# A change to a kernel

A Trainium2 kernel in Tile. Each change is traced through the code before it is run; then its result is given, and at the end why.

## The inputs

From the reference program:

~~~python
D_MODEL = 1024
BATCH = 1
SEQ = 512
DEPTH = 1
DEC_BATCH = 8
DEC_SEQ = 4
PAST_LEN = 4096
PAGE_SIZE = 128
HEAD_A = 64
D_A = D_MODEL
N_HEADS_A = D_A // HEAD_A
D_DECAY_LORA = max(32, round(1.8 * D_MODEL ** 0.5 / 32) * 32)
D_AAA_LORA = max(32, round(1.8 * D_MODEL ** 0.5 / 32) * 32)
D_GATE_LORA = max(32, round(0.6 * D_MODEL ** 0.8 / 32) * 32)
GN_EPS = 64e-5
D_B = D_MODEL
CHUNK = 128
N_GROUPS_B = 8
GROUP_B = D_B // N_GROUPS_B
D_FF = 4 * D_MODEL
D_PLE = 256
N_IN = 3 * D_A + 2 * D_B + 2 * D_MODEL
EPS = 1e-6
kernel_name = "rwkv7_chunk_gmlp_hybrid_step"
_drawn_inputs = setup_inputs
def setup_inputs(seed: int = 0) -> dict:
    key = jax.random.key(seed)
    ks = iter(jax.random.split(key, 40))
    nrm = lambda shape, s: s * jax.random.normal(next(ks), shape, jnp.float32)
    uni = lambda shape, lo, hi: jax.random.uniform(next(ks), shape, jnp.float32, lo, hi)
    L, D = DEPTH, D_MODEL
    return {
        "x_prompt": nrm((BATCH, SEQ, D), 1.0),
        "x_sample": nrm((DEC_BATCH, DEC_SEQ, D), 1.0),
        "state_wkv": nrm((L, DEC_BATCH, N_HEADS_A, HEAD_A, HEAD_A), 0.5),
        "state_shift": nrm((L, DEC_BATCH, D), 1.0),
        "p_prompt": nrm((L, BATCH, SEQ, D_PLE), 1.0),
        "p_sample": nrm((L, DEC_BATCH, DEC_SEQ, D_PLE), 1.0),
        "mix_pre_g": 1.0 + nrm((L, D), 0.05),
        "mix_post_g": 1.0 + nrm((L, D), 0.05),
        "ffn_pre_g": 1.0 + nrm((L, D), 0.05),
        "ffn_post_g": 1.0 + nrm((L, D), 0.05),
        "w_in": nrm((L, D, N_IN), D ** -0.5),
        "mu_rkv": uni((L, 3 * D_A), 0.0, 1.0),
        "mu_wag": uni((L, 3, D), 0.0, 1.0),
        "w0": uni((L, D_A), -3.0, 1.0),
        "w1": nrm((L, D, D_DECAY_LORA), D ** -0.5),
        "w2": nrm((L, D_DECAY_LORA, D_A), 0.1 * D_DECAY_LORA ** -0.5),
        "a0": nrm((L, D_A), 0.5),
        "a1": nrm((L, D, D_AAA_LORA), D ** -0.5),
        "a2": nrm((L, D_AAA_LORA, D_A), 0.3 * D_AAA_LORA ** -0.5),
        "g1": nrm((L, D, D_GATE_LORA), D ** -0.5),
        "g2": nrm((L, D_GATE_LORA, D_A), D_GATE_LORA ** -0.5),
        "k_k": 0.85 + nrm((L, D_A), 0.05),
        "k_a": 1.0 + nrm((L, D_A), 0.05),
        "r_k": nrm((L, N_HEADS_A, HEAD_A), 0.1),
        "lnx_g": 1.0 + nrm((L, D_A), 0.05),
        "lnx_b": nrm((L, D_A), 0.02),
        "vn_g": 1.0 + nrm((L, D_B), 0.05),
        "vn_b": nrm((L, D_B), 0.02),
        "w_s": nrm((L, N_GROUPS_B, CHUNK, CHUNK), 0.5 * CHUNK ** -0.5),
        "b_s": 1.0 + nrm((L, N_GROUPS_B, CHUNK), 0.1),
        "w_out": nrm((L, D, D), D ** -0.5),
        "w_up": nrm((L, D, D_FF), D ** -0.5),
        "w_down": nrm((L, D_FF, D), D_FF ** -0.5),
        "w_pe": nrm((L, D_PLE, D), D_PLE ** -0.5),
        "w_pg": nrm((L, D, D), D ** -0.5),
    }
def setup_inputs(seed=0):
    import zlib
    import numpy as np
    out = dict(_drawn_inputs(seed))
    spreads = {}
    factors = {'w1': 5.821, 'w2': 5.867, 'k_k': 3.183, 'lnx_b': 6.438, 'vn_b': 3.118}
    for name, (base, spread) in spreads.items():
        noise = np.random.default_rng([zlib.crc32(name.encode()), seed]).standard_normal(out[name].shape)
        drawn = base * np.exp(spread * noise) if base else spread * noise
        out[name] = __import__('jax').numpy.asarray(drawn.astype(out[name].dtype))
    for name, factor in factors.items():
        out[name] = (out[name] * factor).astype(out[name].dtype)
    return out
~~~

## The kernel

This version passes the check below. Parts that the changes do not touch are left out, as marked.

~~~python
import ml_dtypes
import numpy as np
import concourse.bass as bass
import concourse.bacc as bacc
import concourse.tile as tile
from concourse import mybir
from concourse.bass_utils import run_bass_kernel_spmd
F32 = mybir.dt.float32
I32 = mybir.dt.int32
F32R = mybir.dt.float32r
BF16 = mybir.dt.bfloat16
AF = mybir.ActivationFunctionType
ALU = mybir.AluOpType
PSUM = bass.MemoryType.PSUM
DRAM = bass.MemoryType.DRAM
D = 1024
KT = D // 128
NP = 512
NB, NS = 8, 4
TS = NB * NS
NT = TS + NP
NX = NB + NT
DFF = 4096
GATES = {2: (0,), 3: (1,), 4: (2,), 5: (3,), 6: (4,), 7: (5,), 8: (6, 7)}
KAPPA = float(0.5 * np.exp(-0.5))
_VEC = ["mu_r", "mu_k", "mu_v", "mu_w", "mu_a", "mu_g", "w0", "a0", "k_k", "k_a", "r_k",
        "lnx_g", "lnx_b", "vn_g", "vn_b", "mix_pre_g", "mix_post_g", "ffn_pre_g", "ffn_post_g"]
_CST = ["ident", "mask0", "mask1", "masks", "maskb", "ones"]
SA, SB = (0, 288), (288, 544)
XA, XB = (8, 296), (296, 552)
# ... lines 31 to 58 left out
def _tiles(w):
    k, n = w.shape
    return np.ascontiguousarray(w.reshape(k // 128, 128, n // 128, 128).transpose(2, 1, 0, 3))
# ... lines 62 to 75 left out
    a["win"] = _tiles(f["w_in"][0])
    w1, a1, g1 = f["w1"][0], f["a1"][0], f["g1"][0]
# ... lines 78 to 88 left out
    ws = f["w_s"][0]
# ... lines 90 to 93 left out
    bs = f["b_s"][0]
# ... lines 95 to 108 left out
_OUT = {"y": (KT, 128, NT), "wkvp": (8, 128, 64), "shift": (128, KT, 9), "wkvs": (8, 128, NB, 64), "cv": (TS, D)}
def _unlayout(r):
    y = r["y"].reshape(D, NT)
    ys = np.ascontiguousarray(y[:, :TS].reshape(D, NS, NB).transpose(2, 1, 0))
    yp = np.ascontiguousarray(y[:, TS:].T)[None]
    wp = np.ascontiguousarray(r["wkvp"].reshape(16, 64, 64).transpose(0, 2, 1))[None, None]
    sh = r["shift"].transpose(2, 1, 0).reshape(9, D)
    ws = np.ascontiguousarray(r["wkvs"].reshape(16, 64, NB, 64).transpose(2, 0, 3, 1))[None]
    cv = np.ascontiguousarray(r["cv"].reshape(NS, NB, D).transpose(1, 0, 2))[None]
    return (yp, ys, wp, np.ascontiguousarray(sh[8:9])[None], ws, np.ascontiguousarray(sh[:8])[None], cv)
def _program(tc, a, o):
    nc = tc.nc
    act, dve, pe, sp, gp = nc.scalar, nc.vector, nc.tensor, nc.sync, nc.gpsimd
    from contextlib import ExitStack
    top = ExitStack()
    cpool = top.enter_context(tc.tile_pool(name="cst", bufs=1))
    hlp = top.enter_context(tc.tile_pool(name="hl", bufs=2 * KT))
    wp = top.enter_context(tc.tile_pool(name="wts", bufs=2))
    ps = top.enter_context(tc.tile_pool(name="ps", bufs=1, space=PSUM))
    def pd(tag):
        return ps.tile([128, 512], F32, name="ps_" + tag, tag=tag, bufs={"d": 2, "s": 2}.get(tag, 1))
    cst = cpool.tile([128, len(_CST), 128], F32, name="cst")
    C = {n: cst[:, j, :] for j, n in enumerate(_CST)}
    vec = cpool.tile([128, len(_VEC), KT], F32, name="vec")
    act.dma_start(out=vec, in_=a["vec"])
    V = {n: vec[:, j, :] for j, n in enumerate(_VEC)}
    der = cpool.tile([128, 10, KT], F32, name="der")
    for j, (n, src, m, c) in enumerate([
            ("om_r", "mu_r", -1.0, 1.0), ("om_k", "mu_k", -1.0, 1.0), ("om_v", "mu_v", -1.0, 1.0),
            ("om_w", "mu_w", -1.0, 1.0), ("om_a", "mu_a", -1.0, 1.0), ("om_g", "mu_g", -1.0, 1.0),
            ("hka", "k_a", 0.5, 0.0), ("omhka", "k_a", -0.5, 1.0), ("w0h", "w0", 0.5, 0.0), ("a0h", "a0", 0.5, 0.0)]):
        V[n] = der[:, j, :]
        dve.tensor_scalar(out=V[n], in0=V[src], scalar1=m, scalar2=c, op0=ALU.mult, op1=ALU.add)
    scanm = cpool.tile([128, 520], BF16, name="scanm")
    act.dma_start(out=scanm, in_=a["scanm"])
    selt = cpool.tile([4, 128], F32R, name="selt")
    blk = cpool.tile([128, 128], F32R, name="blk")
    selw = cpool.tile([128, 2], F32R, name="selw")
# ... lines 147 to 149 left out
    eps = cpool.tile([128, 4], F32, name="eps")
    dve.memset(eps[:, 0:1], 1e-6)
    dve.memset(eps[:, 1:2], 64e-5)
    dve.memset(eps[:, 2:3], 0.0)
    def vcol(n, k):
        return V[n][:, k:k + 1]
    def wsplit(raw, tag, bufs):
        hi = wp.tile(list(raw.shape), F32R, name="w_hi", tag=tag + "hi", bufs=bufs)
        lo = wp.tile(list(raw.shape), F32R, name="w_lo", tag=tag + "lo", bufs=bufs)
        act.copy(out=hi, in_=raw)
        dve.tensor_tensor(out=lo, in0=raw, in1=hi, op=ALU.subtract)
        return hi, lo
    def wload(src, tag="w", kt=KT, bufs=4, scaled=(), k0=0):
        out = ([], [])
        for j in range(0, kt, 4):
            n = min(4, kt - j)
            raw = wp.tile([128, n, 128], F32, name="w_raw", tag=tag + "raw", bufs=2)
            sp.dma_start(out=raw, in_=src[:, j:j + n])
            for c0, c1, v in scaled:
                dve.tensor_tensor(out=raw[:, :, c0:c1], in0=raw[:, :, c0:c1],
                                  in1=V[v][:, k0 + j:k0 + j + n].unsqueeze(2).broadcast_to([128, n, c1 - c0]), op=ALU.mult)
            for q, t in enumerate(wsplit(raw, tag, bufs)):
                out[q].extend(t[:, i] for i in range(n))
        return out
    def dense(out, w, x, cols, ks=range(KT), k0=0, start=True, stop=True):
        ks = list(ks)
        for n, k in enumerate(ks):
            for j, (wi, xi) in enumerate(((0, 0), (0, 1), (1, 0))):
                pe.matmul(out, lhsT=w[wi][k - k0], rhs=x[xi][k][:, cols[0]:cols[1]],
                          start=start and n == 0 and j == 0, stop=stop and n == len(ks) - 1 and j == 2)
    def several(srcs, x, cols, done):
        tags = iter(("d", "d", "b", "s", "s", "m") if len(srcs) > 1 else ("d", "d"))
        p = [[pd(next(tags)) for _ in cols] for _ in srcs]
        for k0 in range(0, KT, 4):
            for src, halves in zip(srcs, p):
                w = wload(src[:, k0:k0 + 4], kt=4)
                for h, c in zip(halves, cols):
                    dense(h[:, 0:c[1] - c[0]], w, x, c, ks=range(k0, k0 + 4), k0=k0, start=k0 == 0, stop=k0 == 4)
        for j, halves in enumerate(p):
            done(j, halves)
    WIN = [(0, 32), (32, 160), (160, 288), (288, 416), (416, 544)]
    def spread(pool, st, tag):
        out = pool.tile([128, NT], F32, name="spread", tag=tag)
        for c0, c1 in (SA, SB):
            p = pd("s")
            for w, (w0, w1) in enumerate(WIN):
                if c0 <= w0 < c1:
                    n = w1 - w0
                    pe.matmul(p[:, w0 - c0:w1 - c0], lhsT=st[0:n, w:w + 1].broadcast_to([n, 128]), rhs=C["ident"][0:n, 0:n],
                              start=True, stop=True)
            act.copy(out=out[:, c0:c1], in_=p[:, 0:c1 - c0])
        return out
    def rsqrt(pool, x, shape, c1, op0, c2, op1, tag):
        y, s, t = (pool.tile(list(shape), F32, name=n, tag=tag + n) for n in ("rq_y", "rq_s", "rq_t"))
        dve.tensor_scalar(out=s, in0=x, scalar1=c1, scalar2=c2, op0=op0, op1=op1)
        dve.tensor_scalar(out=t.bitcast(I32), in0=s.bitcast(I32), scalar1=1, scalar2=None, op0=ALU.logical_shift_right)
        dve.tensor_scalar(out=y.bitcast(I32), in0=t.bitcast(I32), scalar1=-1.0, scalar2=float(0x5F3759DF), op0=ALU.mult,
                          op1=ALU.add)
        for _ in range(3):
            dve.tensor_tensor(out=t, in0=y, in1=y, op=ALU.mult)
            dve.scalar_tensor_tensor(out=t, in0=t, scalar=-0.5, in1=s, op0=ALU.mult, op1=ALU.mult)
            dve.scalar_tensor_tensor(out=y, in0=t, scalar=1.5, in1=y, op0=ALU.add, op1=ALU.mult)
        return y
    def chan_rstd(pool, sumsq, tag):
        p = pd("s")
        dve.memset(p[:, 0:5], 1.0)
        for w, (w0, w1) in enumerate(WIN):
            pe.matmul(p[0:w1 - w0, w:w + 1], lhsT=sumsq[:, w0:w1], rhs=C["ones"][:, 0:1], start=True, stop=True)
        r, s, t = (pool.tile([128, 5], F32, name=n, tag=tag + n) for n in ("cr_r", "cr_s", "cr_t"))
        act.activation(out=r, in_=p[:, 0:5], func=AF.Sqrt, scale=1.0 / D, bias=eps[:, 0:1])
        dve.tensor_scalar(out=s, in0=p[:, 0:5], scalar1=1.0 / D, scalar2=1e-6, op0=ALU.mult, op1=ALU.add)
        dve.reciprocal(out=r, in_=r)
        dve.tensor_tensor(out=t, in0=r, in1=r, op=ALU.mult)
        dve.scalar_tensor_tensor(out=t, in0=t, scalar=-0.5, in1=s, op0=ALU.mult, op1=ALU.mult)
        dve.scalar_tensor_tensor(out=r, in0=t, scalar=1.5, in1=r, op0=ALU.add, op1=ALU.mult)
        return spread(pool, r, tag + "b")
    xh = [hlp.tile([128, NX], F32R, name="xh", tag="hl") for _ in range(KT)]
    xl = [hlp.tile([128, NX], F32R, name="xl", tag="hl") for _ in range(KT)]
    X = (xh, xl)
    with tc.tile_pool(name="p0", bufs=1) as p0:
        xt = p0.tile([128, KT, NX], F32, name="xt")
        acc = p0.tile([128, NT], F32, name="acc0")
        for k in range(KT):
            sp.dma_start(out=xt[:, k], in_=a["xt"][:, k])
            if k == KT - 1:
                sp.dma_start(out=cst, in_=a["cst"])
            sq = acc if k == 0 else p0.tile([128, NT], F32, name="sq0", tag="sq0", bufs=3)
            act.activation(out=sq, in_=xt[:, k, 8:], func=AF.Square)
            if k:
                dve.tensor_tensor(out=acc, in0=acc, in1=sq, op=ALU.add)
        rb = chan_rstd(p0, acc, "r0")
        so = p0.tile([128, KT, 9], F32, name="so")
        for k in range(KT):
            act.copy(out=xh[k][:, 0:8], in_=xt[:, k, 0:8])
            dve.tensor_tensor(out=xl[k][:, 0:8], in0=xt[:, k, 0:8], in1=xh[k][:, 0:8], op=ALU.subtract)
            dve.scalar_tensor_tensor(out=xt[:, k, 8:], in0=xt[:, k, 8:], scalar=vcol("mix_pre_g", k), in1=rb,
                                     op0=ALU.mult, op1=ALU.mult)
            act.copy(out=xh[k][:, 8:], in_=xt[:, k, 8:])
            dve.tensor_tensor(out=xl[k][:, 8:], in0=xt[:, k, 8:], in1=xh[k][:, 8:], op=ALU.subtract)
        act.copy(out=so[:, :, 0:8], in_=xt[:, :, 32:40])
        act.copy(out=so[:, :, 8:9], in_=xt[:, :, NX - 1:NX])
        sp.dma_start(out=o["shift"], in_=so)
    def split_x():
        return [hlp.tile([128, NT], F32R, name="hh", tag="hl") for _ in range(2)]
    rest = ExitStack()
    lor = rest.enter_context(tc.tile_pool(name="lor", bufs=1))
    WH = lor.tile([128, NT], F32R, name="WH")
    AH = lor.tile([128, NT], F32R, name="AH")
    GH = [lor.tile([128, NT], F32R, name=f"GH{j}") for j in range(2)]
    GT = lor.tile([96, NT], F32R, name="GT")
    ew = rest.enter_context(tc.tile_pool(name="ew", bufs=1, reuse_waits="tile"))
    cha = rest.enter_context(tc.tile_pool(name="cha", bufs=1, reuse_waits="tile"))
    with tc.tile_pool(name="dr", bufs=1, space=DRAM) as dr:
        cmd = [dr.tile([128, NT], F32, name=f"cmd{j}") for j in range(KT)]
        ud = [dr.tile([128, NT], F32, name=f"ud{j}") for j in range(KT)]
        mxd = [dr.tile([128, NT], F32, name=f"mxd{j}") for j in range(KT)]
        HS = (slice(0, 64), slice(64, 128))
        c3 = lambda t: t[:, 32:544].rearrange("p (c t) -> p c t", t=64)
        c8 = lambda t: t.rearrange("p (c t) -> p c t", c=8)
        solved = [dr.tile([32, 32, 32], F32, name=f"solved{j}", bufs=1) for j in range(2)]
        def pair_tile(p, name, shape, n):
            pool, b = (cha, 1) if p % n == 0 else (chb, n - 1)
            return pool.tile(shape, F32, name=name, tag=name, bufs=b)
        def rkv(kind, p, pad=0):
            w = wload(a["win"][8 * "rkv".index(kind) + p])
            t = ew.tile([128, NT + pad], F32, name=kind, tag=kind, bufs=2 if kind == "k" else 1)
            pa, pb = pd("d"), pd("d")
            dense(pa[:, 0:296], w, X, (0, 296))
            dense(pb[:, 0:258], w, X, (294, 552))
            mu, om = vcol("mu_" + kind, p), vcol("om_" + kind, p)
            if pad:
                dve.memset(t[:, 0:pad], 0.0)
            u = t[:, pad:]
            act.activation(out=u[:, 0:288], in_=pa[:, 8:296], func=AF.Identity, scale=om)
            act.activation(out=u[:, 288:544], in_=pb[:, 2:258], func=AF.Identity, scale=om)
            for (c0, c1), src in (((0, 32), pa[:, 0:32]), ((33, 288), pa[:, 40:295]), ((288, 544), pb[:, 1:257])):
                dve.scalar_tensor_tensor(out=u[:, c0:c1], in0=src, scalar=mu, in1=u[:, c0:c1], op0=ALU.mult, op1=ALU.add)
            return t
        def head_sum(x, sel, m, ring, tag):
            out = []
            for c0, c1 in (SA, SB):
                n = c1 - c0
                hi = ew.tile([128, 288], F32R, name="hs_hi", tag=tag + "hs_hi", bufs=1)
                lo = ew.tile([128, 288], F32R, name="hs_lo", tag=tag + "hs_lo", bufs=1)
                act.copy(out=hi[:, 0:n], in_=x[:, c0:c1])
                dve.tensor_tensor(out=lo[:, 0:n], in0=x[:, c0:c1], in1=hi[:, 0:n], op=ALU.subtract)
                p_ = pd(ring)[0:m, 0:n]
                pe.matmul(p_, lhsT=sel, rhs=hi[:, 0:n], start=True, stop=False)
                pe.matmul(p_, lhsT=sel, rhs=lo[:, 0:n], start=False, stop=True)
                out.append(p_)
            return out
        def head_inverse(pool, sq, norm, tag, ring):
            rows = ew.tile([2, NT], F32, name="rows", tag="rows", bufs=1)
            for (c0, c1), p_ in zip((SA, SB), head_sum(sq, selw, 2, ring, tag)):
                act.copy(out=rows[:, c0:c1], in_=p_)
            st = pool.tile([64, 17], F32, name="st", tag=tag + "st", bufs=1)
            for h in range(2):
                gp.dma_start(out=st[32 * h:32 * h + 32], in_=rows[h:h + 1].rearrange("o (a b) -> o a b", b=17))
            y = rsqrt(pool, st, (64, 17), *norm, tag)
            q = pool.tile([64, 2, 17], F32R, name="q", tag=tag + "q", bufs=1)
            dve.tensor_copy(out=q[:, 0], in_=y)
            dve.tensor_tensor(out=q[:, 1], in0=y, in1=q[:, 0], op=ALU.subtract)
            inv = pool.tile([4, NT], F32R, name="inv", tag=tag + "inv", bufs=1)
            for j in range(2):
                for h in range(2):
                    gp.dma_start(out=inv[2 * j + h:2 * j + h + 1].rearrange("o (a b) -> o a b", b=17),
                                 in_=q[32 * h:32 * h + 32, j])
            return inv
        def head_spread(inv, ring):
            out = []
            for c0, c1 in (SA, SB):
                p_ = pd(ring)
                pe.matmul(p_[:, 0:c1 - c0], lhsT=selt, rhs=inv[:, c0:c1], start=True, stop=True)
                out.append(p_[:, 0:c1 - c0])
            return out
        def lora2(pool, p, s0):
            l2 = f"l2{s0}"
            raw = pool.tile([128, 2, 128], F32, name="l2raw", tag=l2 + "raw", bufs=1)
            sp.dma_start(out=raw, in_=a["lora2"][p, :, s0:s0 + 2])
            hi = pool.tile([128, 2, 128], F32R, name="l2hi", tag=l2 + "hi", bufs=1)
            lo = pool.tile([128, 2, 128], F32R, name="l2lo", tag=l2 + "lo", bufs=1)
            act.copy(out=hi, in_=raw)
            dve.tensor_tensor(out=lo, in0=raw, in1=hi, op=ALU.subtract)
            if s0 == 2:
                dve.tensor_tensor(out=hi[64:96, 1], in0=raw[64:96, 1], in1=hi[64:96, 1], op=ALU.subtract)
            return hi, lo
        S = [{} for _ in range(8)]
        def front(p):
# ... lines 338 to 340 left out
            sq = ew.tile([128, NT], F32, name="sq", tag="tmp", bufs=1)
# ... lines 342 to 345 left out
            ta = ew.tile([128, NT], F32, name="ta", tag="ta", bufs=1)
            F = ew.tile([128, 8, 65], F32, name="F", tag="F", bufs=1)
            Fp = pair_tile(p, "Fp", [128, 8, 1], 3)
            Ts = ew.tile([128, 40], F32, name="Ts", tag="Ts", bufs=2)
# ... lines 350 to 374 left out
            E = ew.tile([128, 8, 65], F32, name="E", tag="E", bufs=1)
            Es = ew.tile([128, 40], F32, name="Es", tag="Es", bufs=2)
            Fs = ew.tile([128, 40], F32, name="Fs", tag="Fs", bufs=2)
# ... lines 378 to 384 left out
            kk = ew.tile([128, NT], F32, name="kk", tag="kk", bufs=1)
# ... lines 386 to 389 left out
            KR = pair_tile(p, "KR", [128, 8, 2, 64], 3)
            KRs = ew.tile([128, 2, 32], F32, name="KRs", tag="KRs", bufs=2)
            BK = ew.tile([128, 8, 2, 64], F32, name="BK", tag="BK", bufs=1)
            BKs = ew.tile([128, 2, 32], F32, name="BKs", tag="BKs", bufs=2)
# ... lines 394 to 403 left out
            ks = ew.tile([128, NT], F32, name="ks", tag="tmp", bufs=1)
# ... lines 405 to 416 left out
            M = pair_tile(p, "M", [128, 8, 2, 128], 2)
# ... lines 418 to 427 left out
            Ms = ew.tile([64, 2, 64], F32, name="Ms", tag="Ms", bufs=2)
# ... lines 429 to 434 left out
            scr = dr.tile([32, 32, 32], F32, name="scr", tag="scr", bufs=2)
# ... lines 436 to 444 left out
            BKT = pair_tile(p, "BKT", [128, 8, 128], 2)
# ... lines 446 to 451 left out
            BKTs = ew.tile([64, 128], F32, name="BKTs", tag="BKTs", bufs=2)
# ... lines 453 to 458 left out
            ZV = pair_tile(p, "ZV", [128, 9, 128], 2)
            SV = ew.tile([64, 128], F32, name="SV", tag="SV", bufs=2)
# ... lines 461 to 473 left out
            sv = pair_tile(p, "sv", [128, NT], 3)
# ... lines 475 to 478 left out
        def samples(p):
            s = S[p]
            Y = s["Y"]
            SV, Ms, KRs = s["SV"], s["Ms"], s["KRs"]
            Z0 = ewb.tile([128, NB, 64], F32, name="Z0", tag="Z0", bufs=1)
# ... lines 484 to 494 left out
            XT = ewb.tile([128, 64], F32, name="XT", tag="XT", bufs=1)
# ... lines 496 to 498 left out
            Xm = ewb.tile([32, 128], F32, name="Xm", tag="Xm", bufs=1)
# ... lines 500 to 502 left out
            for it in range(3):
# ... lines 504 to 506 left out
                if it < 2:
                    y = ewb.tile([32, 128], F32, name="ysub", tag="ysub", bufs=2)
# ... lines 509 to 518 left out
            for r in HS:
                SX = ewb.tile([64, NB, 64], F32, name="SX", tag="SX", bufs=1)
# ... lines 521 to 526 left out
        def solve(p):
            s = S[p]
            M, scr, out = s["M"], s["scr"], solved[p % 2]
            Xi = ewb.tile([64, 16, 16], F32, name="Xi", tag="Xi", bufs=1)
# ... lines 531 to 533 left out
            tmp = ewb.tile([64, 64], F32, name="tmpi", tag="tmpi", bufs=1)
# ... lines 535 to 544 left out
            XD = ewb.tile([128, 8, 32], F32, name="XD", tag="XD", bufs=1)
# ... lines 546 to 548 left out
            TT = pair_tile(p, "TT", [128, 8, 64], 2)
            dve.memset(TT, 0.0)
            XN = ewb.tile([128, 8, 32], F32, name="XN", tag="XN", bufs=1)
            M2 = ewb.tile([128, 8, 32], F32, name="M2", tag="M2", bufs=1)
# ... lines 553 to 568 left out
            XN = ewb.tile([128, 8, 32], F32, name="XN2", tag="XN", bufs=1)
            M2 = ewb.tile([128, 8, 32], F32, name="M22", tag="M2", bufs=1)
# ... lines 571 to 595 left out
        def chain(p):
            s = S[p]
            M, ZV, KR, TT, F, Y = s["M"], s["ZV"], s["KR"], s["TT"], s["F"], s["Y"]
            for c in range(8):
# ... lines 600 to 607 left out
                Xc = ewb.tile([128, 64], F32, name="Xc", tag="Xc", bufs=3)
# ... lines 609 to 611 left out
                if c:
                    for h, r in enumerate(HS):
                        pe.matmul(py[r, 0:64], lhsT=zv[h][r], rhs=KR[r, c, 1], start=True, stop=False)
                    ZP = ewb.tile([128, 64], F32, name="ZP", tag="ZP", bufs=3)
# ... lines 616 to 638 left out
                if c == 7:
                    yield 0.1
                    fin = ewb.tile([128, 64], F32, name="fin", tag="fin", bufs=1)
                    dve.tensor_tensor(out=fin, in0=pz[:, 0:64], in1=ZP, op=ALU.add)
                    sp.dma_start(out=o["wkvp"][p], in_=fin)
                for h, r in enumerate(HS):
                    pe.matmul(py[r, 0:64], lhsT=zv[h], rhs=M[:, c, h, 64:128], start=c == 0, stop=True)
                yield 1
                act.copy(out=Y[:, 32 + 64 * c:96 + 64 * c], in_=py[:, 0:64])
        def back(p):
            s = S[p]
            Y = s["Y"]
            for (c0, c1), p_ in zip((SA, SB), head_sum(Y, blk, 128, "b", "y")):
                dve.scalar_tensor_tensor(out=Y[:, c0:c1], in0=p_, scalar=-1.0 / 64, in1=Y[:, c0:c1],
                                         op0=ALU.mult, op1=ALU.add)
            yield 1
            sq = ewb.tile([128, NT], F32, name="sqy", tag="sqy", bufs=1)
            act.activation(out=sq, in_=Y, func=AF.Square)
            inv = head_inverse(ewb, sq, (1.0 / 64, ALU.mult, 64e-5, ALU.add), "y", "b")
            yield 6
            for (c0, c1), iv in zip((SA, SB), head_spread(inv, "b")):
                dve.tensor_tensor(out=Y[:, c0:c1], in0=Y[:, c0:c1], in1=iv, op=ALU.mult)
            act.activation(out=Y, in_=Y, func=AF.Identity, scale=vcol("lnx_g", p), bias=vcol("lnx_b", p))
            dve.tensor_tensor(out=Y, in0=Y, in1=s["sv"], op=ALU.add)
            yield 1.5
            hi, lo = lora2(ewb, p, 2)
            for c0, c1 in (SA, SB):
                n = c1 - c0
                p_ = pd("b")
# ... lines 668 to 673 left out
        def gates(p):
            s = S[p]
            cm = ewb.tile([128, NT], F32, name="cm", tag="cm", bufs=2)
            u = ewb.tile([128, NT], F32, name="ul", tag="ul", bufs=1)
            sp.dma_start(out=cm, in_=cmd[p])
            sp.dma_start(out=u, in_=ud[p])
            for col in (48, 40):
                w = wload(a["win"][col + p])
                t = ewb.tile([128, NT], F32, name="gt", tag="gt", bufs=2)
                for (c0, c1), x in zip((SA, SB), (XA, XB)):
                    p_ = pd("d")
                    dense(p_[:, 0:c1 - c0], w, X, x)
                    act.activation(out=t[:, c0:c1], in_=p_[:, 0:c1 - c0], func=AF.Tanh, scale=0.5)
                    yield 2.8
                if col == 48:
                    dve.tensor_tensor(out=cm, in0=cm, in1=u, op=ALU.mult)
                    dve.scalar_tensor_tensor(out=cm, in0=t, scalar=1.0, in1=cm, op0=ALU.add, op1=ALU.mult)
            while not s.get("done"):
                yield 0.5
            Y = s["Y"]
# ... lines 694 to 696 left out
            if p < 7:
                sp.dma_start(out=mxd[p], in_=cm)
        cost = {}
        def weave(*items):
            live = [[it[2], (it[3] - it[2]) / cost.get(it[0], 40.0), it] for it in items]
            spent = {it[0]: 0.0 for it in items}
            while live:
                x = min((x for x in live if len(x[2]) < 5 or x[2][4]()), key=lambda x: x[0])
                try:
                    c = next(x[2][1])
                    spent[x[2][0]] += c
                    x[0] += c * x[1]
                except StopIteration:
                    live.remove(x)
            cost.update(spent)
        late_stack = ExitStack()
        late = late_stack.enter_context(tc.tile_pool(name="late", bufs=1, reuse_waits="tile"))
        vn = late.tile([128, 5, D], F32, name="vn")
        vg = late.tile([TS, D], F32, name="vg")
        vb = late.tile([TS, D], F32, name="vb")
        bs = late.tile([128, 8, 128], F32, name="bs")
        bs4 = late.tile([128, 8, TS], F32, name="bs4")
        ws = late.tile([128, 8, 128], F32, name="ws")
        ws4 = late.tile([TS, 8, TS], F32, name="ws4")
        def gv_done(j, halves):
            gv = late.tile([128, NT], F32, name="gv", tag="gv", bufs=2)
            for (c0, c1), p in zip((SA, SB), halves):
                act.activation(out=gv[:, c0:c1], in_=p[:, 0:c1 - c0], func=AF.Gelu)
            p = pd("s")
            for q in range(4):
                pe.transpose(out=p[:, q * 128:(q + 1) * 128], in_=gv[:, 32 + 128 * q:160 + 128 * q], identity=C["ident"])
            act.copy(out=vn[:, 1:5, j * 128:(j + 1) * 128], in_=p.rearrange("p (q c) -> p q c", c=128))
            p = pd("s")
            pe.transpose(out=p[0:32, 0:128], in_=gv[:, 0:32], identity=C["ident"])
            act.copy(out=vn[0:32, 0, j * 128:(j + 1) * 128], in_=p[0:32, 0:128])
        several([a["win"][32 + j] for j in range(3)], X, (XA, XB), gv_done)
        sp.dma_start(out=bs, in_=a["bs"].partition_broadcast(128))
        sp.dma_start(out=bs4, in_=a["bs4"].partition_broadcast(128))
        sp.dma_start(out=ws, in_=a["ws"])
        sp.dma_start(out=ws4, in_=a["ws4"])
        sp.dma_start(out=vg, in_=a["vng"].partition_broadcast(TS))
        sp.dma_start(out=vb, in_=a["vnb"].partition_broadcast(TS))
        for j in range(3, KT):
            several([a["win"][32 + j]], X, (XA, XB), lambda _, halves: gv_done(j, halves))
        def chunk_mix():
            st = late.tile([128, 5, 2, 6], F32, name="st")
            ag = late.tile([128, 5, 2], F32, name="ag")
            nm = late.tile([128, 5], F32, name="nm")
            dve.memset(ag, 1.0)
            for hh in range(2):
                for w in range(5):
                    n = 32 if w == 0 else 128
                    dve.bn_stats(out=st[0:n, w, hh], in_=vn[0:n, w, hh * 512:(hh + 1) * 512])
            for w in range(5):
                n = 32 if w == 0 else 128
                dve.bn_aggr(out=ag[0:n, w], in_=st[0:n, w])
            rq = rsqrt(late, ag[:, :, 1], (128, 5), 1.0, ALU.mult, 1e-6, ALU.add, "v")
            dve.scalar_tensor_tensor(out=nm, in0=ag[:, :, 0], scalar=-1.0, in1=rq, op0=ALU.mult, op1=ALU.mult)
            yield 4
            for w in range(5):
                n = 32 if w == 0 else 128
                if w % 2:
                    act.activation(out=vn[0:n, w], in_=vn[0:n, w], func=AF.Identity, scale=rq[0:n, w:w + 1],
                                   bias=nm[0:n, w:w + 1])
                else:
                    dve.tensor_scalar(out=vn[0:n, w], in0=vn[0:n, w], scalar1=ag[0:n, w, 0:1], scalar2=rq[0:n, w:w + 1],
                                      op0=ALU.subtract, op1=ALU.mult)
            dve.tensor_tensor(out=ws[0:64, :, 0:64], in0=ws[0:64, :, 0:64],
                              in1=C["mask1"][0:64, 64:128].unsqueeze(1).broadcast_to([64, 8, 64]), op=ALU.mult)
            dve.tensor_tensor(out=ws[64:128, :, 64:128], in0=ws[64:128, :, 64:128],
                              in1=C["mask0"][64:128, 64:128].unsqueeze(1).broadcast_to([64, 8, 64]), op=ALU.mult)
            dve.memset(ws[64:128, :, 0:64], 0.0)
            dve.tensor_tensor(out=ws4, in0=ws4, in1=C["masks"][0:32, 32:64].unsqueeze(1).broadcast_to([TS, 8, TS]),
                              op=ALU.mult)
            yield 2
            for j in range(0, 8, 4):
                p = pd("m")
                pe.matmul(p, lhsT=C["ones"], rhs=ws[:, j:j + 4].rearrange("p a t -> p (a t)"), start=True, stop=True)
                for i in range(4):
                    dve.scalar_tensor_tensor(out=bs[:, j + i], in0=p[:, 128 * i:128 * i + 128], scalar=vcol("vn_b", j + i),
                                             in1=bs[:, j + i], op0=ALU.mult, op1=ALU.add)
            p = pd("m")
            pe.matmul(p[:, 0:256], lhsT=C["ones"][0:32], rhs=ws4.rearrange("p a t -> p (a t)"), start=True, stop=True)
            for j in range(8):
                dve.scalar_tensor_tensor(out=bs4[:, j], in0=p[:, 32 * j:32 * j + 32], scalar=vcol("vn_b", j),
                                         in1=bs4[:, j], op0=ALU.mult, op1=ALU.add)
            yield 3
            for j in range(KT):
                cm = late.tile([128, NT], F32, name="cm", tag="cm", bufs=2)
                p = pd("cx")
                for q in range(4):
                    pe.matmul(p[:, q * 128:(q + 1) * 128], lhsT=vn[:, 1 + q, j * 128:(j + 1) * 128], rhs=ws[:, j],
                              start=True, stop=True)
                dve.scalar_tensor_tensor(out=cm[:, 32:].rearrange("p (q t) -> p q t", q=4),
                                         in0=p.rearrange("p (q t) -> p q t", q=4), scalar=vcol("vn_g", j),
                                         in1=bs[:, j].unsqueeze(1).broadcast_to([128, 4, 128]), op0=ALU.mult, op1=ALU.add)
                p = pd("cy")
                pe.matmul(p[:, 0:32], lhsT=vn[0:32, 0, j * 128:(j + 1) * 128], rhs=ws4[:, j], start=True, stop=True)
                dve.scalar_tensor_tensor(out=cm[:, 0:32], in0=p[:, 0:32], scalar=vcol("vn_g", j), in1=bs4[:, j],
                                         op0=ALU.mult, op1=ALU.add)
                sp.dma_start(out=cmd[j], in_=cm)
                yield 2
            dve.tensor_tensor(out=vn[0:32, 0], in0=vn[0:32, 0], in1=vg, op=ALU.mult)
            dve.tensor_tensor(out=vn[0:32, 0], in0=vn[0:32, 0], in1=vb, op=ALU.add)
            sp.dma_start(out=o["cv"], in_=vn[0:32, 0])
        def mlp_u(j):
            u = ew.tile([128, NT], F32, name="u", tag="u", bufs=1)
            w = wload(a["win"][24 + j])
            for (c0, c1), x in zip((SA, SB), (XA, XB)):
                p = pd("d")
                dense(p[:, 0:c1 - c0], w, X, x)
                act.activation(out=u[:, c0:c1], in_=p[:, 0:c1 - c0], func=AF.Gelu)
            sp.dma_start(out=ud[j], in_=u)
        CUTS = [[(0, 64, "om_w"), (64, 128, "mu_w")], [(0, 64, "om_a"), (64, 128, "mu_a")], [(0, 128, "om_g")],
                [(0, 128, "mu_g")], [(0, 32, "om_g"), (32, 64, "mu_g")]]
        def lora_mm(t):
            w = wload(a["lora1"][t], scaled=CUTS[t])
            p = [pd("d"), pd("d")]
            dense(p[0][:, 0:296], w, X, (0, 296))
            dense(p[1][:, 0:256], w, X, (296, 552))
            return p
        def shifted(p, r0, n):
            u = late.tile([128, NT], F32, name="u2", tag="u2", bufs=2)
            act.copy(out=u[0:n, 0:32], in_=p[0][r0:r0 + n, 0:32])
            dve.memset(u[0:n, 32:33], 0.0)
            act.copy(out=u[0:n, 33:289], in_=p[0][r0:r0 + n, 40:296])
            act.copy(out=u[0:n, 289:544], in_=p[1][r0:r0 + n, 0:255])
            return u
        def added(p, u, n):
            h = late.tile([128, NT], F32, name="hid", tag="hid", bufs=2)
            dve.tensor_tensor(out=h[0:n, 0:288], in0=p[0][0:n, 8:296], in1=u[0:n, 0:288], op=ALU.add)
            dve.tensor_tensor(out=h[0:n, 288:544], in0=p[1][0:n, 0:256], in1=u[0:n, 288:544], op=ALU.add)
            return h
# ... lines 830 to 836 left out
        act.copy(out=AH[0:64], in_=h[0:64])
# ... lines 838 to 851 left out
        def each(fn, js, c):
            for j in js:
                fn(j)
                yield c
        weave(("front", front(0), 0, 1), ("mix", chunk_mix(), 0, 0.7), ("u", each(mlp_u, range(0, 4), 5.6), 0, 1))
        late_stack.close()
        ewb = rest.enter_context(tc.tile_pool(name="ewb", bufs=1, reuse_waits="tile"))
        chb = rest.enter_context(tc.tile_pool(name="chb", bufs=1, reuse_waits="tile"))
        zero = ewb.tile([32, 8, 32], F32, name="zero", tag="Xi", bufs=1)
# ... lines 861 to 864 left out
        for p in range(-1, 9):
            st = []
            if 0 <= p < 8:
                S[p]["Y"] = ewb.tile([128, NT], F32, name="Y", tag="Y", bufs=3)
# ... lines 869 to 881 left out
        for j in range(KT):
            m = S[j]["mixed"]
            if j < 7:
                m = ewb.tile([128, NT], F32, name="mixed", tag="gt", bufs=2)
# ... lines 886 to 892 left out
    with tc.tile_pool(name="fin", bufs=1, reuse_waits="tile") as fp:
        def columns(srcs, x, done):
            several(srcs[:3], x, (SA, SB), done)
            for j in range(3, len(srcs)):
                several([srcs[j]], x, (SA, SB), lambda _, parts: done(j, parts))
        h = fp.tile([128, KT, NT], F32, name="h")
        sp.dma_start(out=h, in_=a["xt"][:, :, 8:])
        cm = [fp.tile([128, NT], F32, name=f"cm{j}") for j in range(KT)]
        pe_sb = fp.tile([128, KT, NT], F32, name="pe_sb")
        acc = fp.tile([128, NT], F32, name="acc")
        tmp = lambda n: fp.tile([128, NT], F32, name=n, tag="ftmp", bufs=4)
        def add_sq(j, sq):
            if j == 0:
                dve.tensor_copy(out=acc, in_=sq)
            else:
                dve.tensor_tensor(out=acc, in0=acc, in1=sq, op=ALU.add)
        def wout_done(j, parts):
            sq = tmp("sq")
            for q, (c0, c1) in zip(parts, (SA, SB)):
                act.activation(out=cm[j][:, c0:c1], in_=q[:, 0:c1 - c0], func=AF.Identity, scale=vcol("mix_post_g", j))
                act.activation(out=sq[:, c0:c1], in_=q[:, 0:c1 - c0], func=AF.Square)
            add_sq(j, sq)
        columns([a["wout"][j] for j in range(KT)], mx, wout_done)
        r1 = chan_rstd(fp, acc, "r")
        pt = fp.tile([128, 2, NT], F32, name="pt")
        sp.dma_start(out=pt, in_=a["pt"])
        P = ([], [])
        for k in range(2):
            P[0].append(fp.tile([128, NT], F32R, name="ph", tag="pp", bufs=4))
            P[1].append(fp.tile([128, NT], F32R, name="pl", tag="pp", bufs=4))
            act.copy(out=P[0][k], in_=pt[:, k])
            dve.tensor_tensor(out=P[1][k], in0=pt[:, k], in1=P[0][k], op=ALU.subtract)
        def embed(js):
            for j in js:
                w = wload(a["wpe"][j], kt=2)
                for tag, (c0, c1) in zip(("cx", "cy"), (SA, SB)):
                    p_ = pd(tag)
                    dense(p_[:, 0:c1 - c0], w, P, (c0, c1), ks=range(2))
                    act.copy(out=pe_sb[:, j, c0:c1], in_=p_[:, 0:c1 - c0])
# ... lines 932 to 947 left out
        for blk in range(4):
            ax = ([], [])
            def up_done(j, parts):
                t = tmp("t")
                for q, (c0, c1) in zip(parts, (SA, SB)):
                    dve.scalar_tensor_tensor(out=t[:, c0:c1], in0=q[:, 0:c1 - c0], scalar=0.0, in1=r2[:, c0:c1],
                                             op0=ALU.max, op1=ALU.mult)
                hi = fp.tile([128, NT], F32R, name="ah", tag="ax", bufs=20)
                lo = fp.tile([128, NT], F32R, name="al", tag="ax", bufs=20)
                act.activation(out=hi, in_=t, func=AF.Square)
                dve.tensor_tensor(out=t, in0=t, in1=t, op=ALU.mult)
                dve.tensor_tensor(out=lo, in0=t, in1=hi, op=ALU.subtract)
                ax[0].append(hi)
                ax[1].append(lo)
            def down_done(j, parts):
                for q, (c0, c1) in zip(parts, (SA, SB)):
                    if blk == 0:
                        act.copy(out=cm[j][:, c0:c1], in_=q[:, 0:c1 - c0])
                    else:
                        dve.tensor_tensor(out=cm[j][:, c0:c1], in0=cm[j][:, c0:c1], in1=q[:, 0:c1 - c0], op=ALU.add)
                if blk == 3:
                    sq = tmp("sq")
                    act.activation(out=sq, in_=cm[j], func=AF.Square)
                    add_sq(j, sq)
# ... lines 972 to 976 left out
        for j in range(KT):
# ... lines 978 to 984 left out
            hx[1].append(lo)
        def gate_done(j, parts):
            sg = tmp("sg")
            for q, (c0, c1) in zip(parts, (SA, SB)):
                act.activation(out=sg[:, c0:c1], in_=q[:, 0:c1 - c0], func=AF.Sigmoid)
                dve.tensor_tensor(out=sg[:, c0:c1], in0=sg[:, c0:c1], in1=pe_sb[:, j, c0:c1], op=ALU.mult)
                dve.tensor_tensor(out=sg[:, c0:c1], in0=sg[:, c0:c1], in1=h[:, j, c0:c1], op=ALU.add)
                sp.dma_start(out=o["y"][j, :, c0:c1], in_=sg[:, c0:c1])
        columns([a["wpg"][j] for j in range(KT)], hx, gate_done)
    top.close()
def kernel(**inputs):
    arrays = _layout(inputs)
    nc = bacc.Bacc("TRN2", target_bir_lowering=False, num_devices=1)
    a = {n: nc.dram_tensor(f"in_{n}", v.shape, mybir.dt.from_np(v.dtype), kind="ExternalInput").ap() for n, v in arrays.items()}
    o = {n: nc.dram_tensor(f"out_{n}", s, F32, kind="ExternalOutput").ap() for n, s in _OUT.items()}
    with tile.TileContext(nc) as tc:
        _program(tc, a, o)
    r = run_bass_kernel_spmd(nc, [{f"in_{n}": v for n, v in arrays.items()}], core_ids=[0])
    return _unlayout({n: r.results[0][f"out_{n}"] for n in _OUT})
~~~

## The check

Each version is built for the chip and then run in the instruction-level simulator with its race detector on. The run must end, and the outputs must be finite and agree with the reference within bounds. A version can fail by a data race, a semaphore race, a deadlock, NaN or inf, wrong values, a read of memory that it has not written, or a refusal by the build. The simulator fills memory that was never written with NaN and refuses most reads of bytes that still belong to an earlier tile. Tile gives a tile its slot at its first write; tiles of one tag take their slots in the order in which the code first writes them, while other ready work may be reordered; a deadlock over slots is found when the kernel is built.

## Change 1, to the kernel above

~~~diff
--- before.py
+++ after.py
@@ -210,11 +210,15 @@
             dve.scalar_tensor_tensor(out=t, in0=t, scalar=-0.5, in1=s, op0=ALU.mult, op1=ALU.mult)
             dve.scalar_tensor_tensor(out=y, in0=t, scalar=1.5, in1=y, op0=ALU.add, op1=ALU.mult)
         return y
-    def chan_rstd(pool, sumsq, tag):
+    def chan_sums(parts):
         p = pd("s")
         dve.memset(p[:, 0:5], 1.0)
         for w, (w0, w1) in enumerate(WIN):
-            pe.matmul(p[0:w1 - w0, w:w + 1], lhsT=sumsq[:, w0:w1], rhs=C["ones"][:, 0:1], start=True, stop=True)
+            for j, sq in enumerate(parts):
+                pe.matmul(p[0:w1 - w0, w:w + 1], lhsT=sq[:, w0:w1], rhs=C["ones"][:, 0:1], start=j == 0,
+                          stop=j == len(parts) - 1)
+        return p
+    def chan_inv(pool, p, tag):
         r, s, t = (pool.tile([128, 5], F32, name=n, tag=tag + n) for n in ("cr_r", "cr_s", "cr_t"))
         act.activation(out=r, in_=p[:, 0:5], func=AF.Sqrt, scale=1.0 / D, bias=eps[:, 0:1])
         dve.tensor_scalar(out=s, in0=p[:, 0:5], scalar1=1.0 / D, scalar2=1e-6, op0=ALU.mult, op1=ALU.add)
@@ -222,33 +226,12 @@
         dve.tensor_tensor(out=t, in0=r, in1=r, op=ALU.mult)
         dve.scalar_tensor_tensor(out=t, in0=t, scalar=-0.5, in1=s, op0=ALU.mult, op1=ALU.mult)
         dve.scalar_tensor_tensor(out=r, in0=t, scalar=1.5, in1=r, op0=ALU.add, op1=ALU.mult)
-        return spread(pool, r, tag + "b")
+        return r
+    def chan_rstd(pool, sumsq, tag):
+        return spread(pool, chan_inv(pool, chan_sums([sumsq]), tag), tag + "b")
     xh = [hlp.tile([128, NX], F32R, name="xh", tag="hl") for _ in range(KT)]
     xl = [hlp.tile([128, NX], F32R, name="xl", tag="hl") for _ in range(KT)]
     X = (xh, xl)
-    with tc.tile_pool(name="p0", bufs=1) as p0:
-        xt = p0.tile([128, KT, NX], F32, name="xt")
-        acc = p0.tile([128, NT], F32, name="acc0")
-        for k in range(KT):
-            sp.dma_start(out=xt[:, k], in_=a["xt"][:, k])
-            if k == KT - 1:
-                sp.dma_start(out=cst, in_=a["cst"])
-            sq = acc if k == 0 else p0.tile([128, NT], F32, name="sq0", tag="sq0", bufs=3)
-            act.activation(out=sq, in_=xt[:, k, 8:], func=AF.Square)
-            if k:
-                dve.tensor_tensor(out=acc, in0=acc, in1=sq, op=ALU.add)
-        rb = chan_rstd(p0, acc, "r0")
-        so = p0.tile([128, KT, 9], F32, name="so")
-        for k in range(KT):
-            act.copy(out=xh[k][:, 0:8], in_=xt[:, k, 0:8])
-            dve.tensor_tensor(out=xl[k][:, 0:8], in0=xt[:, k, 0:8], in1=xh[k][:, 0:8], op=ALU.subtract)
-            dve.scalar_tensor_tensor(out=xt[:, k, 8:], in0=xt[:, k, 8:], scalar=vcol("mix_pre_g", k), in1=rb,
-                                     op0=ALU.mult, op1=ALU.mult)
-            act.copy(out=xh[k][:, 8:], in_=xt[:, k, 8:])
-            dve.tensor_tensor(out=xl[k][:, 8:], in0=xt[:, k, 8:], in1=xh[k][:, 8:], op=ALU.subtract)
-        act.copy(out=so[:, :, 0:8], in_=xt[:, :, 32:40])
-        act.copy(out=so[:, :, 8:9], in_=xt[:, :, NX - 1:NX])
-        sp.dma_start(out=o["shift"], in_=so)
     def split_x():
         return [hlp.tile([128, NT], F32R, name="hh", tag="hl") for _ in range(2)]
     rest = ExitStack()
@@ -710,18 +693,35 @@
                     live.remove(x)
             cost.update(spent)
         late_stack = ExitStack()
-        late = late_stack.enter_context(tc.tile_pool(name="late", bufs=1, reuse_waits="tile"))
-        vn = late.tile([128, 5, D], F32, name="vn")
-        vg = late.tile([TS, D], F32, name="vg")
-        vb = late.tile([TS, D], F32, name="vb")
-        bs = late.tile([128, 8, 128], F32, name="bs")
-        bs4 = late.tile([128, 8, TS], F32, name="bs4")
-        ws = late.tile([128, 8, 128], F32, name="ws")
-        ws4 = late.tile([TS, 8, TS], F32, name="ws4")
+        early = late_stack.enter_context(tc.tile_pool(name="early", bufs=1, reuse_waits="tile"))
+        vn = early.tile([128, 5, D], F32, name="vn")
+        lent = [t for n, b in (("k", 2), ("u", 1), ("ta", 1), ("kk", 1), ("r", 1))
+                for t in (ew.tile([128, NT], F32R, name="gx", tag=n, bufs=b) for _ in range(b))]
+        lent += [ew.tile([128, 8, 2, 64], F32R, name="gx", tag="BK", bufs=1).rearrange("p a b c -> p (a b c)"),
+                 ew.tile([128, NT + 32], F32R, name="gx", tag="v", bufs=1),
+                 cha.tile([128, NT], F32R, name="gx", tag="sv", bufs=1),
+                 cha.tile([128, 8, 2, 64], F32R, name="gx", tag="KR", bufs=1).rearrange("p a b c -> p (a b c)"),
+                 cha.tile([128, 8, 128], F32R, name="gx", tag="BKT", bufs=1).rearrange("p a b -> p (a b)")]
+        t = cha.tile([128, 9, 128], F32R, name="gx", tag="ZV", bufs=1).rearrange("p a b -> p (a b)")
+        lent += [t[:, 0:NT], t[:, NT:2 * NT]]
+        t = cha.tile([128, 8, 2, 128], F32R, name="gx", tag="M", bufs=1).rearrange("p a b c -> p (a b c)")
+        lent += [t[:, j * NT:(j + 1) * NT] for j in range(3)]
+        G = ([t[:, 0:NT] for t in lent[0:KT]], [t[:, 0:NT] for t in lent[KT:2 * KT]])
+        p0_stack = ExitStack()
+        p0 = p0_stack.enter_context(tc.tile_pool(name="p0", bufs=1, reuse_waits="tile"))
+        xt = p0.tile([128, KT, NX], F32, name="xt")
+        sqs = []
+        rb = None
+        def x_in(k):
+            sp.dma_start(out=xt[:, k], in_=a["xt"][:, k])
+            act.activation(out=G[0][k], in_=xt[:, k, 8:], func=AF.Identity, scale=vcol("mix_pre_g", k))
+            dve.scalar_tensor_tensor(out=G[1][k], in0=xt[:, k, 8:], scalar=vcol("mix_pre_g", k), in1=G[0][k], op0=ALU.mult,
+                                     op1=ALU.subtract)
         def gv_done(j, halves):
-            gv = late.tile([128, NT], F32, name="gv", tag="gv", bufs=2)
+            gv = early.tile([128, NT], F32, name="gv", tag="gv", bufs=2)
             for (c0, c1), p in zip((SA, SB), halves):
-                act.activation(out=gv[:, c0:c1], in_=p[:, 0:c1 - c0], func=AF.Gelu)
+                dve.tensor_tensor(out=gv[:, c0:c1], in0=p[:, 0:c1 - c0], in1=rb[:, c0:c1], op=ALU.mult)
+                act.activation(out=gv[:, c0:c1], in_=gv[:, c0:c1], func=AF.Gelu)
             p = pd("s")
             for q in range(4):
                 pe.transpose(out=p[:, q * 128:(q + 1) * 128], in_=gv[:, 32 + 128 * q:160 + 128 * q], identity=C["ident"])
@@ -729,15 +729,65 @@
             p = pd("s")
             pe.transpose(out=p[0:32, 0:128], in_=gv[:, 0:32], identity=C["ident"])
             act.copy(out=vn[0:32, 0, j * 128:(j + 1) * 128], in_=p[0:32, 0:128])
-        several([a["win"][32 + j] for j in range(3)], X, (XA, XB), gv_done)
+        trio = [[pd(t) for t in tags] for tags in (("d", "d"), ("b", "cx"), ("cy", "m"))]
+        acc = None
+        SQ = {(0, 1): (0, 1), (0, 2): (2, 3), (4, 0): (4, 5, 6, 7)}
+        for k0 in (0, 4):
+            for j, halves in enumerate(trio):
+                w = wload(a["win"][32 + j][:, k0:k0 + 4], kt=4)
+                if j == 0:
+                    for k in range(k0, k0 + 4):
+                        x_in(k)
+                    if k0 == 4:
+                        sp.dma_start(out=cst, in_=a["cst"])
+                for h, c in zip(halves, (SA, SB)):
+                    dense(h[:, 0:c[1] - c[0]], w, G, c, ks=range(k0, k0 + 4), k0=k0, start=k0 == 0, stop=k0 == 4)
+                if (k0, j) in SQ:
+                    for k in SQ[k0, j]:
+                        sq = p0.tile([128, NT], F32, name="sq0", tag="sq0", bufs=3)
+                        act.activation(out=sq, in_=xt[:, k, 8:], func=AF.Square)
+                        if acc is None:
+                            acc = sq
+                        else:
+                            t = p0.tile([128, NT], F32, name="acc0", tag="acc0", bufs=2)
+                            dve.tensor_tensor(out=t, in0=acc, in1=sq, op=ALU.add)
+                            acc = t
+                elif (k0, j) == (4, 1):
+                    sums = chan_sums([acc])
+                    r0 = chan_inv(p0, sums, "r0")
+                elif k0 == 4:
+                    rb = spread(p0, r0, "r0b")
+        for j, halves in enumerate(trio):
+            gv_done(j, halves)
+        so = p0.tile([128, KT, 9], F32, name="so")
+        def x_norm(k):
+            act.copy(out=xh[k][:, 0:8], in_=xt[:, k, 0:8])
+            dve.tensor_tensor(out=xl[k][:, 0:8], in0=xt[:, k, 0:8], in1=xh[k][:, 0:8], op=ALU.subtract)
+            dve.scalar_tensor_tensor(out=xt[:, k, 8:], in0=xt[:, k, 8:], scalar=vcol("mix_pre_g", k), in1=rb,
+                                     op0=ALU.mult, op1=ALU.mult)
+            act.copy(out=xh[k][:, 8:], in_=xt[:, k, 8:])
+            dve.tensor_tensor(out=xl[k][:, 8:], in0=xt[:, k, 8:], in1=xh[k][:, 8:], op=ALU.subtract)
+        for j in range(3, KT):
+            several([a["win"][32 + j]], G, (SA, SB), lambda _, halves: gv_done(j, halves))
+            for k in {3: (0, 1), 4: (2, 3), 5: (4, 5), 6: (6, 7)}.get(j, ()):
+                x_norm(k)
+        act.copy(out=so[:, :, 0:8], in_=xt[:, :, 32:40])
+        act.copy(out=so[:, :, 8:9], in_=xt[:, :, NX - 1:NX])
+        sp.dma_start(out=o["shift"], in_=so)
+        p0_stack.close()
+        late = late_stack.enter_context(tc.tile_pool(name="late", bufs=1, reuse_waits="tile"))
+        vg = late.tile([TS, D], F32, name="vg")
+        vb = late.tile([TS, D], F32, name="vb")
+        bs = late.tile([128, 8, 128], F32, name="bs")
+        bs4 = late.tile([128, 8, TS], F32, name="bs4")
+        ws = late.tile([128, 8, 128], F32, name="ws")
+        ws4 = late.tile([TS, 8, TS], F32, name="ws4")
         sp.dma_start(out=bs, in_=a["bs"].partition_broadcast(128))
         sp.dma_start(out=bs4, in_=a["bs4"].partition_broadcast(128))
         sp.dma_start(out=ws, in_=a["ws"])
         sp.dma_start(out=ws4, in_=a["ws4"])
         sp.dma_start(out=vg, in_=a["vng"].partition_broadcast(TS))
         sp.dma_start(out=vb, in_=a["vnb"].partition_broadcast(TS))
-        for j in range(3, KT):
-            several([a["win"][32 + j]], X, (XA, XB), lambda _, halves: gv_done(j, halves))
         def chunk_mix():
             st = late.tile([128, 5, 2, 6], F32, name="st")
             ag = late.tile([128, 5, 2], F32, name="ag")
~~~

### Trace

1. The diff, hunk by hunk.
   - `chan_rstd` splits into `chan_sums` (PSUM tag s), `chan_inv` (tags cr_r, cr_s, cr_t) and a wrapper with `spread`.
   - The old p0 block (xt, acc0, sq0, so, writes of xh and xl) is removed from the top.
   - `early` (vn, gv) is opened. Sixteen operand views `lent` are made over ew tags k, u, ta, kk, r, BK, v and cha tags sv, KR, BKT, ZV, M. A new p0 holds xt, and `x_in` fills G.
   - `gv_done` multiplies PSUM by `rb` before Gelu.
   - `trio` uses banks d,d / b,cx / cy,m. Squares, sums and `spread` are interleaved with it. `x_norm` runs in the j loop, then `so`, the p0 close, the late pool and its six loads.

2. Count and sizes of `lent`. The comprehension gives 2+1+1+1+1 = 6, then BK and v make 8, sv, KR and BKT make 11, two ZV views make 13, and three M views make 16. G[0] is entries 0 to 7, G[1] entries 8 to 15. In elements: BK, KR and BKT have 1024, at least 544. ZV has 9*128 = 1152, at least 1088. M has 8*2*128 = 2048, at least 3*544 = 1632. No two views overlap. In cha, `pair_tile` gives one buffer per tag, matching `bufs=1`. In ew, k has 2 and the others 1, matching `rkv`, `mlp_u` and `front`.

3. Can a lent tile collide with its later owner? G's last read is `several([a["win"][32 + 7]], G, ...)`. The next writers of those tags, `front(0)` and `mlp_u`, are traced after it in `weave`, and same-tag first writes keep code order. The printed lora helpers use `late` and X, not ew. Those owners wait only for finished matmuls, which need nothing from them, so there is no cycle.

4. Operand values. Old operand: x*g*rb, columns 8 to 551. New G[0][k] = F32R(x*g), and G[1][k] = x*g − G[0][k] through mult then subtract. Column 0 of G is column 8 of xt, so SA and SB replace XA and XB correctly. `rb` depends on the column (token) only, so it factors out of the sum over channels. `gv_done` applies it as `p[:, 0:c1 - c0]` times `rb[:, c0:c1]` before Gelu. That DVE instruction has one PSUM input, which is legal. ScalarE then runs in place in SBUF.

5. The trio by hand.
   - (0,0): w loaded; `x_in` of k 0..3; `dense` on d,d with ks 0..3, k-k0 = 0..3, start on the first matmul only.
   - (0,1): b,cx; squares of 0,1. (0,2): cy,m; squares of 2,3.
   - (4,0): `x_in` of k 4..7, cst load, `dense` ks 4..7 with start False and stop at the end; squares of 4..7.
   - (4,1): b,cx closed; sums and r0. (4,2): cy,m closed; `spread`.
   Does any other group's start clear bits of an open one? The Trainium skill (PSUM page) states that a first matmul clears its whole bank on the quadrants written. The six halves have six distinct banks and the sums and spread are in the two s banks. 2+2+4 = 8 banks, so no clearing reaches an open sum.

6. Slots of s: sums take one, and spread's first half the other. The second half takes the sums slot after `act.activation` and `dve.tensor_scalar` of `chan_inv` have read it, and both precede spread's input r. The transposes of `gv_done` take s after the copies of spread. No circular wait. Tag d for j=3 waits for `gv_done(0)`, whose inputs are complete.

7. Squares. sq0 has three slots and eight tiles. `acc` starts as square 0, then t = square 0 + square 1, freeing both. acc0 has two slots: t3 needs t1's slot, freed once t2 has read it. The last sum (eight squares) goes to `chan_sums`; with one part, start and stop are both true. `memset(p[:, 0:5], 1.0)` still covers partitions 32..127 of column 0. All eight squares are traced before `x_norm` overwrites xt.

8. Is a constant read early? The old code loaded cst with k = 7; now it is loaded in (4,0). First readers are `C["ones"]` in (4,1) and `C["ident"]` in (4,2). vec is loaded by `act.dma_start` before `x_in`. Lines 147 to 149 are not printed but preceded the cst load in both versions.

9. Are xh and xl complete before their first reader? `x_norm` runs for 0,1 at j=3, 2,3 at j=4, 4,5 at j=5, 6,7 at j=6. Each writes columns 0:8 and 8: of both. The hl tag has 16 slots, and xh and xl together are 16 tiles. X is first read by the lora and front work afterwards. xt's in-place scaling follows G and square reads in trace order, so those are tracked write-after-read edges. `so` reads columns 32:40 and 551 after all eight k are normalised, as before.

10. Names. `rb` is a local of `_program`, rebound by the spread before any `gv_done` call, so the closure sees the tile. `acc` is rebound later in fin before `add_sq` runs. `chan_rstd(fp, acc, "r")` still returns a spread tile. `late` is bound before `chunk_mix`, `shifted` and `added` run. vn and gv live in early until `late_stack.close()`.

11. Space. Order is early, p0, close p0, late, so closing is last-in first-out. The new p0 now sits beside lor, ew and cha. Bytes: xt 17664, sq0 6528, acc0 4352, rb 2176, so 288, and three 20-byte tiles: 31068. Late without early: vg, vb, bs, ws 16384; bs4, ws4 2048; cm, u2, hid 13056; that is 31488 before st and the small tiles. early (20480 + 4352) is what left late. p0 thus stays below the footprint that already fitted beside the same pools, small-tile padding aside. The v lending asks for NT+32; `front`'s pad is unprinted, and at worst the tag grows 128 bytes.

12. Region reuse from p0 to late: the late loads land on bytes of xt, squares or rb. Readers of rb include `gv_done(7)` and of xt the `so` copies; the `so` tile is read by the shift DMA. All are traced before `p0_stack.close()`, so the releases depend on them. late to ewb makes the same kind of hand-over with the same option, but the guarantee comes from Tile tracking every accessor before releasing a tile.

13. Engine rules. F32R operands are written as F32R by ScalarE and DVE. Moving widths are 288 and 256, inside one bank. View offsets such as NT elements (2176 bytes) are element-aligned, and dim 0 steps one partition row throughout.

14. Weighing. No fault emerges. The riskiest access is the use of front's buffers as G through flattened views; the last `several(..., G, ...)` standing before `weave` closes it. Remaining doubt lies in the space total and in how the builder treats lent F32R tiles sharing tags with F32 ones. The forecast is that the version passes.

Verdict before the run: it passes the check (chance of passing: 87 in 100).

### Result

The version passed the check.

## Why change 1 passed

A near version read memory that it had not written, or went out of bounds:

~~~text
RuntimeError: Attempt to read data for sbuf tensor xt_171 (id: 49) accessed memory that's uninitialized
~~~

From that version to this one:

~~~diff
--- before.py
+++ after.py
@@ -732,4 +732,5 @@
         trio = [[pd(t) for t in tags] for tags in (("d", "d"), ("b", "cx"), ("cy", "m"))]
         acc = None
+        SQ = {(0, 1): (0, 1), (0, 2): (2, 3), (4, 0): (4, 5, 6, 7)}
         for k0 in (0, 4):
             for j, halves in enumerate(trio):
@@ -742,6 +743,6 @@
                 for h, c in zip(halves, (SA, SB)):
                     dense(h[:, 0:c[1] - c[0]], w, G, c, ks=range(k0, k0 + 4), k0=k0, start=k0 == 0, stop=k0 == 4)
-                if k0 == 0 or j == 0:
-                    for k in ((0, 1), (2, 3), (4, 5))[j] if k0 == 0 else (6, 7):
+                if (k0, j) in SQ:
+                    for k in SQ[k0, j]:
                         sq = p0.tile([128, NT], F32, name="sq0", tag="sq0", bufs=3)
                         act.activation(out=sq, in_=xt[:, k, 8:], func=AF.Square)
@@ -752,8 +753,8 @@
                             dve.tensor_tensor(out=t, in0=acc, in1=sq, op=ALU.add)
                             acc = t
-                elif j == 1:
+                elif (k0, j) == (4, 1):
                     sums = chan_sums([acc])
                     r0 = chan_inv(p0, sums, "r0")
-                else:
+                elif k0 == 4:
                     rb = spread(p0, r0, "r0b")
         for j, halves in enumerate(trio):
~~~

The easiest place to break is the order of the squares against the loads. `xt` arrives in two batches: `x_in(k)` runs for 0 to 3 at `(0, 0)` and for 4 to 7 at `(4, 0)`. The table `SQ = {(0, 1): (0, 1), (0, 2): (2, 3), (4, 0): (4, 5, 6, 7)}` squares only columns whose load is already written: 0 to 3 after the first batch, 4 to 7 after the `x_in` loop inside `(4, 0)`.

The near version squared `((0, 1), (2, 3), (4, 5))[j] if k0 == 0 else (6, 7)`. At `k0 == 0`, `j == 2` it issued `act.activation(out=sq, in_=xt[:, k, 8:], func=AF.Square)` for k = 4 and 5, one batch before their DMA. Its message names `xt_171` as uninitialized, which fits that read; the instruction itself is not named.

The rule is that of Tile's dependency tracking: dependencies follow the order in which the code writes the accesses, so a load written later cannot feed an earlier read; it is ordered behind it. On a chip (not run) the squares of 4 and 5 would take whatever bytes lay there, and `rb` would be wrong for every token.

The lent G tiles hold as well: their last reads, in `several([a["win"][32 + j]], G, (SA, SB), ...)`, stand before `weave`.

The trace in hindsight. Step 5 decided it: it lists `x_in` of 0 to 3, squares 0,1 and 2,3, then `x_in` of 4 to 7 before squares 4 to 7, so every load precedes its read. It did not put that as a question, and step 14 named the lent G buffers as the riskiest access instead. Step 7 checked the squares only against slots and the later overwrite.

Recounted: 16 operand views, 8 PSUM banks, 31068 bytes for p0 and 31488 for late before `st`.

Steps 3, 8 and 11 rest partly on unprinted lines (writers between the G reads and `weave`, the setup before `cst`, the pad in `front`). The pass settles in the simulator and build the doubts of step 14: the space total and F32R tiles sharing tags with F32 ones.

To carry over. When loads are split into batches inside a loop and other work is spread over the same trips, list for each trip which slices are loaded and which are read, and check that each read stands after its own load in the code.
